# A change to a kernel

A Trainium2 kernel in raw Bass. Each change is traced through the code before it is run; then its result is given, and at the end why.

## The inputs

From the reference program:

~~~python
D_MODEL = 1024
BATCH = 1
SEQ = 512
DEPTH = 2
DEC_BATCH = 8
DEC_SEQ = 4
PAST_LEN = 1024
PAGE_SIZE = 128
N_MIXERS = 2
N_NSA = (DEPTH + 1) // 2
N_ML = DEPTH // 2
NSA_HEADS = 16
NSA_KV_HEADS = 4
NSA_HPG = NSA_HEADS // NSA_KV_HEADS
HEAD_DIM = D_MODEL // NSA_HEADS
CMP_LEN = 32
CMP_STRIDE = 16
CMP_HID = HEAD_DIM
SEL_BLK = 64
SEL_TOPK = 16
WINDOW = 512
Q_BLK = 128
FORCE_BONUS = 1e4
NSA_Q_W = NSA_HEADS * HEAD_DIM
NSA_KV_W = NSA_KV_HEADS * HEAD_DIM
NSA_IN = NSA_Q_W + 6 * NSA_KV_W + 3 * NSA_HEADS
ML_HEADS = 8
ML_DQK = D_MODEL // (2 * ML_HEADS)
ML_DV = D_MODEL // ML_HEADS
ML_CHUNK = 64
ML_QK_W = ML_HEADS * ML_DQK
ML_V_W = ML_HEADS * ML_DV
ML_IN = 2 * ML_QK_W + 2 * ML_V_W + 2 * ML_HEADS
D_FF = 4 * D_MODEL
CONV_W = 3
RMS_EPS = 1e-6
MASK_NEG = -1e30
kernel_name = "nsa_mlstm_hybrid_decode_step"
~~~

The reference program's inputs, by name, type and shape:

~~~text
x_prompt: float32 [1, 512, 1024]
x_sample: float32 [8, 4, 1024]
cache_nsa_kv: float32 [1, 80, 128, 4, 4, 64]
cache_nsa_win: float32 [1, 8, 512, 2, 4, 64]
state_mlstm_C: float32 [1, 8, 8, 128, 64]
state_mlstm_n: float32 [1, 8, 8, 64]
state_mlstm_m: float32 [1, 8, 8]
state_ffn_conv: float32 [2, 8, 2, 8192]
page_table: int32 [8, 8]
norm_g: float32 [2, 4, 1024]
w_nsa_in: float32 [1, 1024, 2608]
w_nsa_out: float32 [1, 1024, 1024]
w_cmp1: float32 [1, 2, 32, 64, 64]
w_cmp2: float32 [1, 2, 64, 64]
cmp_pos: float32 [1, 32, 2, 64]
w_ml_in: float32 [1, 1024, 3088]
b_ml_gate: float32 [1, 2, 8]
ml_head_norm: float32 [1, 1024]
w_ml_out: float32 [1, 1024, 1024]
w_ffn_up: float32 [2, 1024, 8192]
ffn_conv_w: float32 [2, 3, 8192]
ffn_conv_b: float32 [2, 8192]
w_ffn_down: float32 [2, 4096, 1024]
~~~

## The kernel

This version passes the check below. Parts that the changes do not touch are left out, as marked.

~~~python
from contextlib import ExitStack
import concourse.bass as bass
import numpy as np
from concourse import mybir
F32 = mybir.dt.float32
I32 = mybir.dt.int32
ALU = mybir.AluOpType
ACT = mybir.ActivationFunctionType
AX = mybir.AxisListType.X
P = 128
D = 1024
KT = D // P
SEQ = 512
NB, NS = 8, 4
SMP = NB * NS
T = SEQ + SMP
# ... lines 17 to 24 left out
HEADS, GROUPS, HPG, HD = 16, 4, 4, 64
ROWS = NS * HEADS
NCMP, NCMP_P = 63, 31
NSEL = 17
WIN = 512
MLH, DQK, DV = 8, 64, 128
TILES = [(i * P, P) for i in range(SEQ // P)] + [(SEQ, SMP)]
# ... lines 32 to 34 left out
def tables():
# ... lines 36 to 58 left out
    place = np.arange(NCMP)
# ... lines 60 to 144 left out
def trunk(nc, A, O, at, n_const):
    ctx = ExitStack()
    with ctx:
# ... lines 148 to 151 left out
        PS = ctx.enter_context(nc.psum_tensor("PS", [P, 8, 512], F32))
# ... lines 153 to 156 left out
        CONST = sb("CONST", n_const)
# ... lines 158 to 165 left out
        ones = sb("ones", P)
# ... lines 167 to 171 left out
        ARENA = 30900
        arena = sb("arena", ARENA)
        def const(name, dims=None, **kw):
            c, rows, n = at[name]
            ap = CONST[0:rows, c:c + n]
            return ap.rearrange(dims, **kw) if dims else ap
        ident = CONST[:, at["ident"][0]:at["ident"][0] + P]
        def area(start):
            place = [start]
# ... lines 181 to 193 left out
        QT = a(KT * T, "p (n t) -> p n t", n=KT)
# ... lines 195 to 200 left out
        BP = a(8)
# ... lines 202 to 212 left out
        ST = a(4 * 6, "p (s f g) -> p s f g", s=4, f=3)
# ... lines 214 to 246 left out
        YS4 = [[(0, quad(arena[:, u0_ + 16 * HALF:u0_ + 20 * HALF]))],
               [(0, quad(ring[:, SLOT:SLOT + 4 * HALF]))],
               [(0, quad(ring[:, SLOT + 4 * HALF:SLOT + 7 * HALF])),
                (3, quad(arena[:, free0 + 1536:free0 + 1536 + HALF]))],
               [(0, quad(arena[:, free0 + 1536 + HALF:free0 + 1536 + 3 * HALF])),
                (2, quad(CONST[:, P + 1536:P + 1536 + 2 * HALF]))]]
# ... lines 253 to 256 left out
        SI = arena[:, KT * T:KT * T + 1024].rearrange("p (t q) -> p t q", t=8)
        SO = [arena[:, c:c + 1152] for c in (16000, 32 * T)]
        XO = arena[:, 8704:8704 + 5 * D].rearrange("p (i c) -> p i c", i=5)
        YR = arena[:, 4352:4352 + 5 * D].rearrange("p (i c) -> p i c", i=5)
# ... lines 261 to 263 left out
        SELK = [ring[:, (2 + b) * 2048:(3 + b) * 2048].rearrange("p (g c) -> p g c", g=PAGES) for b in range(2)]
# ... lines 265 to 268 left out
        assert s_.place[0] <= 4 * KVW
# ... lines 270 to 279 left out
        SST, SE = s_(12), s_(60)
        GR = PTS[0:48, 0:2, :].rearrange("p s c -> p (s c)")[:, 0:T]
        PCN, AT = arena[:, g_at:g_at + 64], arena[:, g_at + 64:g_at + 64 + P]
        OP = CONST[:, P:P + 256]
        m_ = area(0)
        QM = m_(4 * T, "p (n t) -> p n t", n=4)
        KM = m_(4 * T, "p (n t) -> p n t", n=4)
        VA = m_(5 * MLH * (DV + 1), "p (i h v) -> p i h v", i=5, h=MLH)
        OS = m_(KT * T, "p (k t) -> p k t", k=KT)
        NUM = m_(2 * MLH * (DV + 1), "p (s c h v) -> p s c h v", s=2, c=4, h=2)
        KW = m_(5 * 512, "p (i h d) -> p i h d", i=5, h=MLH)
        r_at = m_.place[0]
        IG, LF, BB, MS_, R1, C1, WI, EM = (m_(T, rows=MLH) for _ in range(8))
        SQH = arena[0:SMP, r_at:r_at + 1024].rearrange("p (h v) -> p h v", h=MLH)
        KB = arena[0:SMP, r_at:r_at + 1024].rearrange("p (s b d) -> p s b d", s=2, b=NB)
# ... lines 295 to 300 stand in the diff
        TK = m_(160, "p (i q h) -> p i q h", i=5, q=4)
        DCB = m_(96, "p (h g) -> p h g", h=MLH)
        CS = m_(8 * (DV + 1), "p (n g v) -> p n g v", n=4, g=2)
        MST = m_(2 * 8 * 8, "p (s q h) -> p s q h", s=2, q=8)
        MSTS = m_(8 * 8, "p (q h) -> p q h", rows=SMP, q=8)
        MP, DC, GB, DCT = m_(12, rows=MLH), m_(12, rows=MLH), m_(2, rows=MLH), m_(8, rows=MLH)
        DD = m_(96, "p (h g) -> p h g", rows=MLH, h=MLH)
        CT0 = m_(MLH * 4 * (DV + 1), "p (h q v) -> p h q v", h=MLH, q=4)
        N0 = m_(512, "p (h d) -> p h d", rows=NB, h=MLH)
        NR = m_(P, rows=SMP)
        C0 = ring[:, 0:4096].rearrange("p (h b d) -> p h b d", h=MLH, b=NB)
        CO = KW[:, 0].rearrange("p (n g) d -> p n g d", g=2)
# ... lines 313 to 318 stand in the diff
        s_par, s_wg, s_w1, s_pt = sem("s_par"), sem("s_wg"), sem("s_w1l"), sem("s_pt")
        s_w = [sem(f"s_ring{i}") for i in range(RING)]
        s_cst, s_xp, s_xe = sem("s_cst"), sem("s_xp"), sem("s_xe")
        s_sq, s_ss, s_rt, s_nrm = sem("s_sq"), sem("s_ss"), sem("s_rt"), sem("s_nrm")
        s_sqz, s_sqx = sem("s_sqz"), sem("s_sqx")
        s_dc, s_gth = sem("s_dc"), sem("s_gth")
# ... lines 325 to 335 left out
        s_mst, s_gte, s_qke, s_ve, s_oe, s_lg, s_row = (
            sem(n) for n in ("s_mst", "s_gte", "s_qke", "s_ve", "s_oe", "s_lg", "s_row"))
        s_sqm, s_tkm, s_tkv, s_ktm, s_kwv, s_rd = (
            sem(n) for n in ("s_sqm", "s_tkm", "s_tkv", "s_ktm", "s_kwv", "s_rd"))
        s_c0, s_c0t, s_c0e, s_c0d, s_qx = (sem(n) for n in ("s_c0", "s_c0t", "s_c0e", "s_c0d", "s_qx"))
        s_ma, s_md1, s_mex, s_md2, s_sn, s_mi1, s_mit, s_md3, s_md4 = (
            sem(n) for n in ("s_ma", "s_md1", "s_mex", "s_md2", "s_sn", "s_mi1", "s_mit", "s_md3", "s_md4"))
# ... lines 343 to 381 left out
        def turn_engines(name):
            kind = name[0]
# ... lines 384 to 406 left out
        def turned(a_, bank):
            for g2 in range(2):
                for l2 in range(2):
                    dst = CT[64 * l2:64 * l2 + 64, a_ % 3].rearrange("p g c j -> p g (c j)")[:, g2:4:2, :]
                    src = PS[64 * g2:64 * g2 + 64, bank, l2:512:2]
                    yield g2, dst, src.rearrange("p (g x) -> p g x", g=2)
        def turned_pair(t, bank):
            for g2 in range(2):
                for l2 in range(2):
                    dst = CT[64 * l2:64 * l2 + 64, t % 3].rearrange("p g c j -> p g (c j)")[:, g2:4:2, :]
                    src = PS[64 * g2:64 * g2 + 64, bank, :].rearrange("p (g j l s) -> p l g j s", g=2, l=2, s=8)
# ... lines 418 to 420 left out
        def head_rows(p, gp, g2, bank):
            rows = slice(64 * g2, 64 * g2 + 64)
            src = PS[rows, bank, gp * P:(gp + 1) * P].rearrange("p (x g h) -> p g h x", g=4, h=HPG)
# ... lines 424 to 484 left out
        def nsa_pe(pe, out_part):
# ... lines 486 to 590 left out
            def turn_keys(n, b, q):
# ... lines 592 to 597 left out
                for j in range(4):
                    src = (SELK[b][:, 4 * (q % 2) + j, (q // 2) * P:(q // 2 + 1) * P] if q < 4
# ... lines 600 to 642 left out
            def peer_sums(p):
                pe.wait_ge(s_pcn, p + 1)
                mm(PS[0:NCMP, 7, P:2 * P], PCN[:, 0:NCMP], const("peers"), start=True, stop=True).then_inc(s_at, 1)
# ... lines 646 to 649 left out
            def turn_window(p):
# ... lines 651 to 659 left out
                tr(PS[0:NCMP, TURN_BANK[k], P:2 * P], SP_[:, 1600:1663], ident).then_inc(s_jp, 1)
            def turn_selected(p):
# ... lines 662 to 670 left out
                tr(PS[0:SMP, TURN_BANK[k], 0:P], SP_[:, 1024:1056], ident).then_inc(s_jp, 1)
# ... lines 672 to 768 left out
        def nsa_act(act):
            copy = nc.scalar.copy
            def gelu(e1):
                act.wait_ge(s_t2, e1 + 1)
                for c in range(2):
                    last = nc.scalar.activation(GL[0:HD, c, :, 0:NCMP], T2[0:HD, c, :, 0:NCMP], ACT.Gelu_apprx_tanh,
                                                bias=BP[0:HD, c:c + 1])
# ... lines 776 to 788 left out
            for p in range(NP + 2):
# ... lines 790 to 805 left out
                if p < NP:
# ... lines 807 to 819 left out
                    for g2 in range(2):
# ... lines 821 to 824 left out
                        nc.scalar.activation(PB[:, u % 6, 0:w], SB[:, u % 4, 0:w], ACT.Exp, scale=-1.0,
                                             bias=ST[:, p % 4, 0, g2:g2 + 1],
# ... lines 827 to 842 left out
            def exps(p, r, br):
                w, c0 = (NCMP, 1056, 544)[br], KC0[br]
                act.wait_ge(s_snm, 3 * p + r + 1)
                nc.scalar.activation(SP_[:, c0:c0 + w], SP_[:, c0:c0 + w], ACT.Exp, scale=-1.0,
                                     bias=SST[:, 4 * br:4 * br + 1],
# ... lines 848 to 857 left out
            def second_batch(n, heads_of):
# ... lines 859 to 872 left out
                for c in range(2):
                    last = nc.scalar.activation(GL[:, c, :, 0:NCMP], T2[:, c, :, 0:NCMP], ACT.Gelu_apprx_tanh,
                                                bias=BP[:, c:c + 1])
# ... lines 876 to 904 left out
        def nsa_dve(dve, chain):
# ... lines 906 to 932 left out
            def biased(p, heads=(0, 1)):
# ... lines 934 to 948 left out
                for g2 in heads:
# ... lines 950 to 954 left out
                    bias = const("negd")[:, (3 - i) * P:512]
# ... lines 956 to 958 left out
            def weighed(p):
# ... lines 960 to 975 left out
                for g2 in range(2):
                    u = 2 * p + g2
                    c = 24 * (n // 4) + 12 * g2 + 3 * (n % 4) + br
                    v.tensor_scalar(PB[:, u % 6, 0:w], PB[:, u % 6, 0:w], st[:, 2, g2:g2 + 1],
                                    G[:, i, c:c + 1], ALU.mult, ALU.mult).then_inc(s_sc, 1)
# ... lines 981 to 1021 left out
            def queries(p):
                if p >= 1:
                    dve.wait_ge(s_sqk, 3 * p)
                for gp in range(2):
                    for g2 in range(2):
# ... lines 1027 to 1029 left out
                        src = QT[rows, 4 * gp:4 * gp + 4, SEQ + 8 * p:SEQ + 8 * p + 8]
# ... lines 1031 to 1079 left out
            def share(p, r, br):
# ... lines 1081 to 1083 left out
                v.tensor_scalar(SP_[:, c0:c0 + w], SP_[:, c0:c0 + w], SST[:, 4 * br + 3:4 * br + 4],
                                GS[:, p, br:br + 1], ALU.mult, ALU.mult).then_inc(s_ssc, 1)
            def sample_front(p):
# ... lines 1087 to 1091 left out
                reduced(SP_[:, 1600:1663], PS[:, 7, 64:64 + NCMP], const("s_cmp"), -FLOOR, 0).then_inc(s_snm, 1)
                fc.link(v.memset(turn[0:1, 1:2], 0.0))
                reduced(SP_[:, 1568:1600], PS[:, 7, 32:64], new, SST[:, 8:9], 2).then_inc(s_snm, 1)
            def sample_shares(p):
# ... lines 1096 to 1098 left out
                v.tensor_scalar(PCN[:, 0:NCMP], SP_[:, 1600:1663], SST[:, 3:4], None, ALU.mult).then_inc(s_pcn, 1)
                dve.wait_ge(s_pcn, p + 1)
                v.tensor_scalar(SP_[:, 1600:1663], PCN[:, 0:NCMP], GS[:, p, 0:1], None, ALU.mult).then_inc(s_ssc, 1)
# ... lines 1102 to 1155 left out
        W129 = DV + 1
        INTER = [(0, 1, 2), (3, 4, 5), (6, 7)]
        OUT_ORDER = [0, 1, 6, 7, 2, 3, 4, 5]
        def out_slot(m):
            return W_MO + (0, 2, 3, 1)[m // 2]
        def turned_heads(k):
# ... lines 1162 to 1167 stand in the diff
            cols = lambda k: w_ml[:, :, k * 256:(k + 1) * 256]
            sp.wait_ge(s_mm, M_DN[0] + 16)
            with nc.allow_non_contiguous_dma(reason="80 gate biases and maxima change places"):
                sp.dma_start(GB, A["b_ml_gate"][0].rearrange("g h -> h g")).then_inc(s_mst, 16)
                sp.dma_start(MP[:, 4:12], A["state_mlstm_m"][0].rearrange("b h -> h b")).then_inc(s_mst, 16)
# ... lines 1173 to 1178 stand in the diff
            for q in range(4):
                sp.dma_start(NR[8 * q:8 * q + 8, :].rearrange("h (b d) -> h b d", b=2),
                             A["state_mlstm_n"][0, 2 * q:2 * q + 2].rearrange("b h d -> h b d")).then_inc(s_c0, 16)
            sp.dma_start(N0.rearrange("b h d -> b (h d)"), A["state_mlstm_n"][0].rearrange("b h d -> b (h d)"))\
# ... lines 1183 to 1190 stand in the diff
            sp.wait_ge(s_cso, 16 * (MLH + 1))
            load(W_MO + 2, outs(1))
            load(W_MO + 3, outs(2))
            sp.wait_ge(s_mm, M_MOG + 16)
            load(W_MO + 1, outs(3))
        def ml_pe(pe, x_sum, z_sum):
            mm, tr = nc.tensor.matmul, nc.tensor.transpose
            col = slice(SEQ, T)
            idn = ident[0:8, 0:8]
# ... lines 1200 to 1219 left out
            def token_columns():
                pe.wait_ge(s_qke, 16)
                pe.wait_ge(s_lg, 7)
                for i, (t0, rows) in enumerate(TILES):
                    for q, row in enumerate((WI, EM, LF, C1)):
                        tr(PS[0:rows, 4, 32 * i + 8 * q:32 * i + 8 * q + 8], row[:, t0:t0 + rows], idn)
                tr(PS[0:NB, 5, 128:136], DC[:, 4:12], idn)
                pe.wait_ge(s_cst2, 1)
                mm(PS[:, 5, 0:96], ones[0:MLH, :], DD.rearrange("p h g -> p (h g)"), start=True, stop=True)\
                    .then_inc(s_tkm, 1)
            def turn_keys(i):
                t0, rows = TILES[i]
                if i >= 2:
                    pe.wait_ge(s_kwv, i - 1)
                for n in range(4):
                    last = tr(PS[0:rows, 6 + i % 2, n * P:(n + 1) * P], KM[:, n, t0:t0 + rows], ident)
                last.then_inc(s_ktm, 1)
            pe.wait_ge(s_gte, 4)
            for m in range(10):
                pr, i = divmod(m, 5)
# ... lines 1240 to 1245 left out
                t0, rows = TILES[i]
                r0 = k0 % RING
                for k in range(KT):
                    if i < 4:
                        last = mm(PS[0:rows, m % 4, :], HT[:, k, t0:t0 + rows], R[:, r0:r0 + 2, k, :],
# ... lines 1251 to 1256 left out
                last.then_inc(s_mm, 1)
                if m == 3:
                    token_columns()
                elif 4 <= m <= 8:
                    turn_keys(m - 4)
# ... lines 1262 to 1285 stand in the diff
                if u % 4 == 0:
                    pe.wait_ge(s_w[k0 % RING], loaded(k0))
                if u >= 2:
                    pe.wait_ge(s_oe, u - 1)
                else:
                    pe.wait_ge(s_tkv, 1)
# ... lines 1292 to 1295 left out
            def intra(u):
                n, c = divmod(u, 4)
                pe.wait_ge(s_md2, scored(u))
                if u:
                    pe.wait_ge(s_md3, u)
                for h2 in range(2):
                    last = mm(PS[:, 3, h2 * W129:(h2 + 1) * W129], SM[:, 0, h2, :], VA[:, c, 2 * n + h2, :],
# ... lines 1303 to 1309 stand in the diff
                    rows = slice(64 * (h % 2), 64 * (h % 2) + 64)
                    c0 = 256 + 32 * (h // 2)
                    last = mm(PS[0:SMP, 6 + h % 2, c0:c0 + 32], KM[rows, h // 2, col], QM[rows, h // 2, col],
                              start=True, stop=True)
                last.then_inc(s_ma, 1)
            def turn_state(j):
                if j == 0:
                    pe.wait_ge(s_c0, 16 * (MLH + 5))
                if j < 2:
                    pe.wait_ge(s_md2, 2)
                else:
                    pe.wait_ge(s_c0e, j - 1)
                if j == 0:
                    last = tr(PS[:, 6, 0:32], NR, ident[0:32, 0:32])
                else:
                    for q in range(4):
                        last = tr(PS[:, 6 + j % 2, q * P:(q + 1) * P],
                                  C0[:, j - 1, 2 * q:2 * q + 2, :].rearrange("p b d -> p (b d)"), ident)
                last.then_inc(s_c0t, 1)
            def state_update(h):
# ... lines 1330 to 1336 left out
                mm(PS[:, 6 + h % 2, :], VA[0:SMP, 4, h, 0:DV], KB[0:SMP, h % 2].rearrange("p b d -> p (b d)"),
                   start=True, stop=True).then_inc(s_cu, 1)
            def sum_update():
                pe.wait_ge(s_cn, 7)
                mm(PS[0:NB, 6, :], const("s_own"), KW[0:SMP, 4].rearrange("p h d -> p (h d)"), start=True, stop=True)\
# ... lines 1342 to 1441 left out
            for m in range(4):
                pe.wait_ge(*((s_md2, scored(15)), (s_md4, 16), (s_mi1, 16), (s_md3, 16))[m])
# ... lines 1444 to 1471 left out
        def ml_act(act, x_squares, root):
            copy = nc.scalar.copy
            def gate_rows(h):
                act.wait_ge(s_mst, 32)
                act.wait_ge(s_mm, M_MG + 1 + 9 * h)
                for g, row in enumerate((IG, LF)):
                    nc.scalar.activation(row[:, half(h)], PS[32 * g:32 * g + MLH, h, 0:HALF], ACT.Identity,
                                         bias=GB[:, g:g + 1]).then_inc(s_gte, 1)
            def query_keys(h, n):
                act.wait_ge(s_mm, M_MG + 2 + 9 * h + n)
                dst = (QM if n < 4 else KM)[:, n % 4, half(h)]
# ... lines 1483 to 1495 left out
            nc.scalar.activation(R1, LF, ACT.Abs).then_inc(s_lg, 1)
            act.wait_ge(s_lg, 1)
            nc.scalar.activation(R1, R1, ACT.Exp, scale=-1.0).then_inc(s_lg, 1)
            act.wait_ge(s_lg, 2)
            nc.scalar.activation(R1, R1, ACT.Ln, bias=ones[0:MLH, 0:1]).then_inc(s_lg, 1)
# ... lines 1501 to 1503 left out
            act.wait_ge(s_row, 1)
            nc.scalar.activation(WI, WI, ACT.Exp).then_inc(s_lg, 1)
            nc.scalar.activation(EM, MS_, ACT.Exp, scale=-1.0).then_inc(s_lg, 1)
            nc.scalar.activation(LF, LF, ACT.Exp).then_inc(s_lg, 1)
            nc.scalar.activation(DC, DC, ACT.Exp).then_inc(s_lg, 1)
            def squares(u):
                n, c = divmod(u, 4)
# ... lines 1511 to 1517 stand in the diff
            def head_root(n):
                act.wait_ge(s_ms, n + 1)
                st = MST[:, n % 2]
                nc.scalar.activation(st[:, 4, :], st[:, 3, :], ACT.Sqrt, bias=eps[:, 0:1], scale=1.0 / DV)\
# ... lines 1522 to 1532 left out
            def sample_rows(g):
                act.wait_ge(s_sn, g + 1)
                bank = (7, 6, 7)[g]
                for j, h in enumerate(INTER[g]):
                    last = nc.scalar.activation((RT, RR)[h // 4][0:SMP, (h % 4) * W129:(h % 4 + 1) * W129],
# ... lines 1538 to 1550 stand in the diff
                    act.wait_ge(s_ma, scored(u))
                    for h2 in range(2):
                        last = nc.scalar.activation(NUM[:, n % 2, c, h2, :], PS[:, 2, h2 * W129:(h2 + 1) * W129], ACT.Copy,
# ... lines 1554 to 1559 stand in the diff
                m, h = divmod(u, 2)
# ... lines 1561 to 1567 stand in the diff
                        state_copy(j)
                elif u == 12:
                    sample_rows(0)
                elif u == 13:
                    sample_rows(1)
# ... lines 1573 to 1580 left out
            nc.scalar.activation(MSTS[:, 4, :], MSTS[:, 3, :], ACT.Sqrt, bias=eps[0:SMP, 0:1], scale=1.0 / DV)\
# ... lines 1582 to 1587 left out
        def ml_dve(dve, chain):
# ... lines 1589 to 1591 left out
            v.memset(VA[:, :, :, DV:W129], 1.0)
# ... lines 1593 to 1598 left out
            chain.link(v.scalar_tensor_tensor(out=LF, in0=LF, scalar=0.0, in1=R1, op0=ALU.min, op1=ALU.subtract))
            chain.link(v.tensor_tensor_scan(BB, EM, LF, 0.0, ALU.mult, ALU.add))
            chain.link(v.tensor_tensor_scan(MS_[:, 0:SEQ], LF[:, 0:SEQ], IG[:, 0:SEQ], 0.0, ALU.add, ALU.max))
            dve.wait_ge(s_mst, 32)
# ... lines 1603 to 1608 left out
            tt(R1, BB, MS_, ALU.subtract)
# ... lines 1610 to 1616 left out
            tt(DC, DC, MP, ALU.add).then_inc(s_row, 1)
            def spread_decays():
                dve.wait_ge(s_lg, 7)
                tt(DD, DC.unsqueeze(1).to_broadcast([MLH, MLH, 12]),
                   ident[0:8, 0:8].unsqueeze(2).to_broadcast([MLH, MLH, 12]), ALU.mult).then_inc(s_cst2, 1)
            def token_columns():
# ... lines 1623 to 1626 left out
                v.tensor_copy(DCT, PS[0:NB, 5, 128:136]).then_inc(s_tkv, 1)
# ... lines 1628 to 1635 left out
                dve.wait_ge(s_tkv, 1)
                dve.wait_ge(s_soo, 160)
            def weighted_keys(i):
                rows = TILES[i][1]
                dve.wait_ge(s_ktm, i + 1)
                tt(KW[0:rows, i], PS[0:rows, 6 + i % 2, :].rearrange("p (h d) -> p h d", h=MLH),
                   TK[0:rows, i, 2, :].unsqueeze(2).to_broadcast([rows, MLH, DQK]), ALU.mult).then_inc(s_kwv, 1)
# ... lines 1643 to 1662 left out
            def sum_add():
                dve.wait_ge(s_c0, 16 * (MLH + 5))
                chain.link(tt(N0, N0, DCT.unsqueeze(2).to_broadcast([NB, MLH, DQK]), ALU.mult))
                dve.wait_ge(s_cu, MLH + 1)
                tt(N0, N0, PS[0:NB, 6, :].rearrange("p (h d) -> p h d", h=MLH), ALU.add).then_inc(s_cn, 1)
            def ratios(st, done):
                chain.link(v.reciprocal(st[:, 2, :], st[:, 0, :]))
                done()
                chain.link(tt(st[:, 3, :], st[:, 1, :], st[:, 2, :], ALU.mult))
                tt(st[:, 3, :], st[:, 3, :], st[:, 2, :], ALU.mult).then_inc(s_ms, 1)
            def scales(st):
                chain.link(v.reciprocal(st[:, 5, :], st[:, 4, :]))
                chain.link(tt(st[:, 6, :], st[:, 5, :], st[:, 2, :], ALU.mult))
            def denominators(n):
                st = MST[:, n % 2]
                d = NUM[:, n % 2].rearrange("p c h v -> p (c h) v")[:, :, DV]
                chain.link(v.scalar_tensor_tensor(out=st[:, 0, :], in0=d, scalar=-1.0, in1=d, op0=ALU.mult, op1=ALU.max))
                by_chunk = st[:, 0, :].rearrange("p (c h) -> p c h", c=4)
                chain.link(tt(by_chunk, by_chunk, TK[:, 0:4, 1, 2 * n:2 * n + 2], ALU.max))
                ratios(st, lambda: dve.wait_ge(s_sqm, 8 * (n + 1)))
            def normed_heads(n):
# ... lines 1684 to 1687 left out
                tt(num, num, st[:, 6, :].unsqueeze(2).to_broadcast([P, 8, DV]), ALU.mult).then_inc(s_hv, 1)
            def gated(n):
                dve.wait_ge(s_mt, n + 1)
                dve.wait_ge(s_mrt, 2 * n + 2)
                for h2 in range(2):
                    v.scalar_tensor_tensor(out=turned_heads(2 * n + h2)[:, 0:SEQ], in0=PS[:, 6 + h2, :],
                                           scalar=HN[:, 2 * n + h2:2 * n + h2 + 1], in1=OS[:, 2 * n + h2, 0:SEQ],
                                           op0=ALU.mult, op1=ALU.mult).then_inc(s_mo, 1)
            def sample_biased():
                dve.wait_ge(s_ma, 2)
# ... lines 1698 to 1704 stand in the diff
                last.then_inc(s_md2, 1)
            def sample_add(g):
                dve.wait_ge(s_sn, 4 + g)
                dve.wait_ge(s_sne, g + 1)
                bank = (6, 7, 4)[g]
                for j, h in enumerate(INTER[g]):
                    num = (RT, RR)[h // 4][0:SMP, (h % 4) * W129:(h % 4 + 1) * W129]
                    last = tt(num, num, PS[0:SMP, bank, j * W129:(j + 1) * W129], ALU.add)
                last.then_inc(s_sna, 1)
            sample_heads = [row[0:SMP, 0:4 * W129].rearrange("p (h v) -> p h v", h=4) for row in (RT, RR)]
            def sample_denominators():
                dve.wait_ge(s_sna, 3)
                dve.wait_ge(s_cu, MLH)
                for r, num in enumerate(sample_heads):
                    d = num[:, :, DV]
                    last = v.scalar_tensor_tensor(out=MSTS[:, 0, 4 * r:4 * r + 4], in0=d, scalar=-1.0, in1=d,
                                                  op0=ALU.mult, op1=ALU.max)
                    for h in range(4):
                        v.tensor_tensor_reduce(out=SQH[:, 4 * r + h, :], in0=num[:, h, 0:DV], in1=num[:, h, 0:DV],
                                               scale=1.0, scalar=0.0, op0=ALU.mult, op1=ALU.add,
# ... lines 1725 to 1727 left out
                chain.link(tt(MSTS[:, 0, :], MSTS[:, 0, :], TK[0:SMP, 4, 1, :], ALU.max))
                ratios(MSTS, lambda: None)
            def sample_normed():
                dve.wait_ge(s_mrt, 9)
                scales(MSTS)
                for r, num in enumerate(sample_heads):
                    last = tt(num[:, :, 0:DV], num[:, :, 0:DV],
                              MSTS[:, 6, 4 * r:4 * r + 4].unsqueeze(2).to_broadcast([SMP, 4, DV]), ALU.mult)
                last.then_inc(s_hv, 1)
            def sample_gated():
                dve.wait_ge(s_mt, 5)
                for h in range(MLH):
# ... lines 1740 to 1755 stand in the diff
                                                      op0=ALU.mult, op1=ALU.add)
# ... lines 1757 to 1766 stand in the diff
                    normed_heads(n - 1)
                elif n and c == 3:
                    gated(n - 1)
                dve.wait_ge(s_mit, u + 1)
                dve.wait_ge(s_mi1, u + 1)
                if c == 0 and n >= 2:
                    dve.wait_ge(s_mt, n - 1)
                num = NUM[:, n % 2, c, :, :]
                ps = PS[:, 3, 0:2 * W129].rearrange("p (h v) -> p h v", h=2)
                if c:
                    tt(num, num, ps, ALU.add).then_inc(s_md3, 1)
                else:
                    v.tensor_copy(num, ps).then_inc(s_md3, 1)
# ... lines 1780 to 1791 left out
            dve.wait_ge(s_md3, 16)
            denominators(3)
            sample_add(2)
            sample_denominators()
            normed_heads(3)
            gated(3)
            sample_normed()
            sample_gated()
# ... lines 1800 to 1816 stand in the diff
                    pool.wait_ge(s_cu, h - 1)
                else:
                    pool.wait_ge(s_kwv, 5)
                g.tensor_tensor(KB[0:SMP, h % 2], KW[0:SMP, 4, h, :].unsqueeze(1).to_broadcast([SMP, NB, DQK]), own,
                                ALU.mult).then_inc(s_kb, 1)
            def decayed(h):
                pool.wait_ge(s_c0t, h + 2)
                g.tensor_tensor(C0[:, h], C0[:, h], DCB[:, h, 4:12].unsqueeze(2).to_broadcast([P, NB, DQK]), ALU.mult)\
                    .then_inc(s_c0d, 1)
            def store(h):
# ... lines 1827 to 1839 stand in the diff
                elif s in (3, 4, 5, 6):
                    if s == 3:
                        pool.wait_ge(s_tkv, 1)
                        pool.wait_ge(s_c0, 16 * (MLH + 5))
# ... lines 1844 to 1874 left out
        def up_blocks(l, g):
            ka, kg = up_slots(l, g)
            c = slice((g % 2) * P, (g % 2) * P + P)
# ... lines 1878 to 1896 left out
        def _(sp):
            def slot(k, src):
# ... lines 1899 to 1901 left out
                sp.dma_start(R[:, r], src).then_inc(s_w[r], 16)
            sp.dma_start(CONST[:, 0:P], A["const"][:, 0:P]).then_inc(s_x, 16)
# ... lines 1904 to 1916 left out
            sp.dma_start(CONST[:, P:n_const], A["const"][:, P:n_const]).then_inc(s_wg, 16)
# ... lines 1918 to 1981 left out
        def _(pe):
# ... lines 1983 to 1985 left out
            def setup():
# ... lines 1987 to 2006 left out
                tr(PS[:, 7, 0:64], RNG[0:64, :], ident[0:64, 0:64]).then_inc(s_xp, 1)
# ... lines 2008 to 2034 left out
                tr(PS[:, 7, 384:512], RCB[:, :], ident).then_inc(s_xp, 1)
# ... lines 2036 to 2190 left out
            def residual_out():
                for n, (i, hf) in enumerate(PIECES):
                    t0, rows = TILES[i]
# ... lines 2194 to 2343 left out
            def turn_piece(n, bank):
                i, hf = PIECES[n]
                t0, rows = TILES[i]
# ... lines 2347 to 2349 left out
            def turn_roots(bank, tiles, done):
                pe.wait_ge(s_rt, summed(7, done))
                for i in tiles:
                    t0, rows = TILES[i]
# ... lines 2354 to 2385 left out
        def _(act):
            copy = nc.scalar.copy
            def setup():
# ... lines 2389 to 2397 left out
                def kept(i, hf):
                    t0, rows = TILES[i]
# ... lines 2400 to 2403 left out
                    else:
                        act.wait_ge(s_xe, XE["h4"])
                        copy(XT[:, :, t0:t0 + rows], PS[:, 2, 0:256].rearrange("p (k t) -> p k t", k=8)).then_inc(s_sq, 1)
# ... lines 2407 to 2474 left out
            def project():
                for n in range(8):
# ... lines 2477 to 2480 left out
                    nc.scalar.activation(halves(QT[:, n, :]), PS[:, 2 * (n % 4):2 * (n % 4) + 2, 0:HALF], ACT.Copy,
                                         scale=const("qscale")[:, n:n + 1]).then_inc(s_qe, 1)
# ... lines 2483 to 2493 left out
            def ffn(l):
                cw = CW[:, :].rearrange("p (l j c) -> p l j c", l=2, j=3)
                cb = CB[:, :].rearrange("p (l c) -> p l c", l=2)
                def newest(g):
                    u = FU * l + g
                    for ag in range(2):
# ... lines 2500 to 2504 left out
                        nc.scalar.activation(CV[:, 2 * (g % 2) + ag, :], U[:, 2 * (g % 2) + ag, 2:562], ACT.Identity,
                                             bias=cb[:, l, n:n + 1], scale=cw[:, l, 2, n:n + 1]).then_inc(s_c1, 1)
# ... lines 2507 to 2579 left out
        def _(dve):
            v = nc.vector
            chain = Chain(dve, s_dc)
            def setup():
# ... lines 2584 to 2593 left out
                def scaled_tile(i):
                    t0, rows = TILES[i]
                    for hf in range(2):
                        dve.wait_ge(s_xp, NORMAL[i] + hf + 1)
                        ps = PS[:, 4 * (i % 2) + 2 + hf, :].rearrange("p (k t) -> p k t", k=4)
# ... lines 2599 to 2616 left out
                v.tensor_tensor(HT[:, :, SEQ:T], PS[:, 2, 256:512].rearrange("p (k t) -> p k t", k=8),
                                NG[:, 0:8].unsqueeze(2).to_broadcast([P, 8, SMP]), ALU.mult).then_inc(s_xe, 1)
# ... lines 2619 to 2644 left out
            def joined_runs(idx, cols, plain=()):
# ... lines 2646 to 2652 left out
                for n, (a_, b_) in enumerate(runs):
                    if a_ in plain:
                        v.scalar_tensor_tensor(out=ZT[:, a_, cols], in0=ZT[:, a_, cols], scalar=gain(idx, a_),
                                               in1=RR[:, cols], op0=ALU.mult, op1=ALU.mult).then_inc(s_dc, 1)
# ... lines 2657 to 2664 left out
            def scaled(idx, h, ks=range(KT)):
                for k in ks:
                    v.scalar_tensor_tensor(out=HT[:, k, half(h)], in0=XT[:, k, half(h)], scalar=gain(idx, k),
                                           in1=RR[:, half(h)], op0=ALU.mult, op1=ALU.mult).then_inc(s_nrm, 1)
# ... lines 2669 to 2772 left out
            def ffn(l):
# ... lines 2774 to 2817 left out
                def gated(g):
# ... lines 2819 to 2825 left out
                    tt(y[:, SEQ:T].rearrange("p (b s) -> p b s", b=NB),
                       ca[:, 512:560].rearrange("p (b s) -> p b s", b=NB)[:, :, 2:6],
                       cg[:, 512:560].rearrange("p (b s) -> p b s", b=NB)[:, :, 2:6], ALU.mult).then_inc(s_y, 1)
# ... lines 2829 to 2848 left out
                def pair_out(cp):
                    c = 4 * l + cp
                    p1, q7, q5 = P1T[0], Q7T[0], P1T[1]
                    ps = lambda j: PS[:, (7 * cp + j) % 8, 0:HALF]
                    z1, z2 = ZT[:, 2 * cp, :], ZT[:, 2 * cp + 1, :]
                    dve.wait_ge(s_da, 3 * c + 3)
                    tt(z1[:, 0:HALF], p1, ps(1), add).then_inc(s_de, 1)
                    dve.wait_ge(s_dp, 6 * c + 6)
                    tt(p1, p1, ps(5), add).then_inc(s_de, 1)
# ... lines 2858 to 2863 left out
                    tt(z1[:, HALF:T], p1, ps(2), add).then_inc(s_de, 1)
                    dve.wait_ge(s_mm, M_DN[l] + 4 * cp + 4)
                    tt(z2[:, 0:HALF], q7, ps(6), add).then_inc(s_de, 1)
                    dve.wait_ge(s_de, 7 * c + 7)
                    dve.sem_inc(s_z, 2)
                def last_pair(h):
                    c, p1, q7 = 3, P1T[1], Q7T[1]
                    ps = lambda j: PS[:, (7 * 3 + j) % 8, 0:HALF]
                    z1, z2 = ZT[:, 6, :], ZT[:, 7, :]
                    if h == 0:
                        dve.wait_ge(s_da, 3 * c + 1)
                        dve.wait_ge(s_dp, 6 * c + 2)
                        tt(z1[:, 0:HALF], p1, ps(1), add).then_inc(s_de, 1)
                        dve.wait_ge(s_dp, 6 * c + 4)
                        tt(p1, p1, ps(5), add).then_inc(s_de, 1)
# ... lines 2879 to 2883 left out
                        tt(z2[:, 0:HALF], q7, ps(6), add).then_inc(s_de, 1)
                        dve.wait_ge(s_dp, 6 * c + 6)
                        tt(p1, p1, ps(2), add).then_inc(s_de, 1)
                    else:
                        dve.wait_ge(s_mm, M_DN[0] + FD)
                        tt(z2[:, HALF:T], q7, ps(4), add).then_inc(s_de, 1)
                        dve.wait_ge(s_de, 7 * c + 5)
                        tt(z1[:, HALF:T], p1, ps(4), add).then_inc(s_de, 1)
# ... lines 2892 to 2906 left out
            def finish():
# ... lines 2908 to 2910 left out
                for n, (i, hf) in enumerate(PIECES):
# ... lines 2912 to 2920 left out
                    v.scalar_tensor_tensor(out=y, in0=PS[0:rows, bank, :], scalar=RS[1][0:rows, i:i + 1], in1=y,
                                           op0=ALU.mult, op1=ALU.add).then_inc(s_nrm, 1)
# ... lines 2923 to 3035 left out
~~~

## The check

Each version is built for the chip and then run in the instruction-level simulator with its race detector on. The run must end, and the outputs must be finite and agree with the reference within bounds. A version can fail by a data race, a semaphore race, a deadlock, NaN or inf, wrong values, a read of memory that it has not written, or a refusal by the build. The simulator fills memory that was never written with NaN and refuses most reads of bytes that still belong to an earlier tile.

## Change 1, to the kernel above

~~~diff
--- before.py
+++ after.py
@@ -295,6 +295,7 @@
         EXS = arena[0:SMP, r_at + 2 * T:r_at + 2 * T + 256].rearrange("p (h t) -> p h t", h=MLH)
         SMS = arena[0:SMP, r_at + 2 * T + 256:r_at + 2 * T + 512].rearrange("p (h t) -> p h t", h=MLH)
         QX = arena[:, r_at + 6 * T:r_at + 6 * T + 1024].rearrange("p (h q t) -> p h q t", h=MLH, q=4)
+        rd_at = m_.place[0]
         RD = m_(512, "p (s c) -> p s c", rows=MLH, s=2)
         EX = m_(512, "p (s h t) -> p s h t", s=2, h=2)
         SM = m_(512, "p (s h t) -> p s h t", s=2, h=2)
@@ -313,6 +314,9 @@
         SQ5 = OS
         def squared(idx):
             return SQ5 if idx in (5, 6) else SQ
+        RB = [CONST[:, P + 1024 * b:P + 1024 * (b + 1)].rearrange("p (h t) -> p h t", h=2) for b in range(2)]
+        SQJ = [arena[:, rd_at:rd_at + 256].rearrange("p (h v) -> p h v", h=2), SM[:, 1]]
+        rsc = nc.dram_tensor("decay_scratch", (MLH, T), F32, kind="Internal").ap()
         gsc = nc.dram_tensor("gate_scratch", (SMP, 48), F32, kind="Internal").ap()
         xsc = nc.dram_tensor("residual_scratch", (T, D), F32, kind="Internal").ap()
         s_x, s_x1, s_x2, s_x3 = sem("s_x"), sem("s_x1"), sem("s_x2"), sem("s_x3")
@@ -1162,6 +1166,8 @@
             return (QM if k % 2 == 0 else KM)[:, k // 2, :]
         def scored(u):
             return u + 2 if u else 1
+        def opened(u):
+            return u + 1 if u < 2 else u + 2
         def ml_loads(sp):
             def load(k, src):
                 sp.dma_start(R[:, k % RING], src).then_inc(s_w[k % RING], 16)
@@ -1173,6 +1179,14 @@
             for k in range(10):
                 sp.wait_ge(s_mm, freed(W_ML + k - RING))
                 load(W_ML + k, cols(k))
+            def decay_rows(n):
+                src = rsc[2 * n:2 * n + 2, 0:SEQ].unsqueeze(0).to_broadcast([P, 2, SEQ])
+                sp.dma_start(RB[n % 2], src).then_inc(s_mst, 16)
+            sp.wait_ge(s_row, 1)
+            sp.dma_start(rsc[:, :], R1).then_inc(s_mst, 16)
+            sp.wait_ge(s_mst, 48)
+            decay_rows(0)
+            decay_rows(1)
             sp.wait_ge(s_mm, M_MV + 10)
             for h in range(MLH):
                 sp.dma_start(C0[:, h], A["state_mlstm_C"][0, :, h].rearrange("b v d -> v b d")).then_inc(s_c0, 16)
@@ -1183,8 +1197,12 @@
                 .then_inc(s_c0, 16)
             sp.wait_ge(s_mm, M_MOG + 4)
             load(W_ML + 12, cols(10))
+            sp.wait_ge(s_rd, 5)
+            decay_rows(2)
             sp.wait_ge(s_mm, M_MOG + 8)
             load(W_ML + 13, cols(11))
+            sp.wait_ge(s_rd, 9)
+            decay_rows(3)
             outs = lambda m: w_mo[:, :, m * 256:(m + 1) * 256]
             sp.wait_ge(s_mm, M_MOG + 12)
             load(W_MO, outs(0))
@@ -1262,24 +1280,20 @@
             def front(u):
                 n, c = divmod(u, 4)
                 toks = slice(c * P, (c + 1) * P)
-                pe.wait_ge(s_rd, scored(u))
                 if u == 0:
                     pe.wait_ge(s_ve, 10)
                     pe.wait_ge(s_kwv, 5)
                 else:
                     pe.wait_ge(s_md2, scored(u - 1))
                     pe.wait_ge(s_md4, u)
-                mm(PS[:, 0, 0:256], ones[0:MLH, :], RD[:, (scored(u) - 1) % 2, :], start=True, stop=True)
                 for h2 in range(2):
                     rows = slice(64 * h2, 64 * h2 + 64)
-                    mm(PS[:, h2, 256:384], KM[rows, n, toks], QM[rows, n, toks], start=True, stop=True)
+                    mm(PS[:, h2, 384:512], KM[rows, n, toks], QM[rows, n, toks], start=True, stop=True)
                 if c:
                     pe.wait_ge(s_mi1, u)
                     mm(PS[:, 2, 0:2 * W129], QM[:, n, toks], CS[:, n, :, :], start=True, stop=True)
-                for h2 in range(2):
-                    last = mm(PS[64 * h2:64 * h2 + 64, 1, 0:W129], KW[:, c, 2 * n + h2, :], VA[:, c, 2 * n + h2, :],
-                              start=True, stop=True)
-                last.then_inc(s_ma, 1)
+                mm(PS[:, 1, 0:2 * W129], KW[:, c, 2 * n:2 * n + 2, :].rearrange("p h d -> p (h d)"),
+                   VA[:, c, 2 * n:2 * n + 2, :], start=True, stop=True).then_inc(s_ma, 1)
             def gate_half(u):
                 m, h = divmod(u, 2)
                 k0 = W_ML + (8, 9, 12, 13)[m // 2]
@@ -1303,7 +1317,7 @@
                               start=True, stop=True)
                 last.then_inc(s_mit, 1)
             def sample_scores():
-                pe.wait_ge(s_rd, 2)
+                pe.wait_ge(s_rd, 1)
                 mm(PS[0:SMP, 6, 0:256], ones[0:MLH, 0:SMP], RD[:, 1, :], start=True, stop=False)
                 mm(PS[0:SMP, 6, 0:256], C1[:, col], idn.unsqueeze(2).to_broadcast([8, 8, SMP]), start=False, stop=True)
                 for h in range(MLH):
@@ -1511,7 +1525,7 @@
                 act.wait_ge(s_md3, u + 1)
                 if u >= 2:
                     act.wait_ge(s_sqm, 2 * (u - 1))
-                junk = (EX, SM)[u % 2][:, 1]
+                junk = SQJ[u % 2]
                 for h2 in range(2):
                     nc.scalar.activation(junk[:, h2, :], NUM[:, n % 2, c, h2, 0:DV], ACT.Square,
                                          accum_out=MST[:, n % 2, 1, 2 * c + h2:2 * c + h2 + 1]).then_inc(s_sqm, 1)
@@ -1538,13 +1552,20 @@
                                                 PS[0:SMP, bank, j * W129:(j + 1) * W129], ACT.Copy,
                                                 scale=TK[0:SMP, 4, 0, h:h + 1])
                 last.then_inc(s_sne, 1)
+            def decays(u):
+                n, c = divmod(u, 4)
+                act.wait_ge(s_rd, u + 2)
+                if u == 0:
+                    act.wait_ge(s_tkv, 1)
+                for h2 in range(2):
+                    last = nc.scalar.activation(EX[:, u % 2, h2, :], EX[:, u % 2, h2, :], ACT.Exp,
+                                                bias=TK[:, c, 3, 2 * n + h2:2 * n + h2 + 1])
+                last.then_inc(s_mex, 1)
+            decays(0)
             for u in range(16):
                 n, c = divmod(u, 4)
-                act.wait_ge(s_md1, scored(u))
-                for h2 in range(2):
-                    last = nc.scalar.activation(EX[:, 0, h2, :], EX[:, 0, h2, :], ACT.Exp,
-                                                bias=TK[:, c, 3, 2 * n + h2:2 * n + h2 + 1])
-                last.then_inc(s_mex, 1)
+                if u < 15:
+                    decays(u + 1)
                 if c:
                     if n >= 2:
                         act.wait_ge(s_mt, n - 1)
@@ -1554,6 +1575,8 @@
                                                     scale=TK[:, c, 0, 2 * n + h2:2 * n + h2 + 1])
                     last.then_inc(s_mi1, 1)
                 else:
+                    if u:
+                        act.wait_ge(s_md3, u)
                     act.sem_inc(s_mi1, 1)
                 if u:
                     squares(u - 1)
@@ -1561,7 +1584,7 @@
                 act.wait_ge(s_mm, M_MOG + u + 1)
                 copy(OS[:, m, half(h)], PS[:, 4 + u % 2, 0:HALF]).then_inc(s_oe, 1)
                 if u == 0:
-                    act.wait_ge(s_md1, 2)
+                    act.wait_ge(s_md1, 1)
                     nc.scalar.activation(EXS, EXS, ACT.Exp).then_inc(s_mex, 1)
                 elif u in (2, 3, 4, 5):
                     for j in ((0, 1), (2, 3), (4, 5, 6), (7, 8))[u - 2]:
@@ -1698,7 +1721,7 @@
                 tt(EXS, PS[0:SMP, 6, 0:256].rearrange("p (h t) -> p h t", h=MLH),
                    const("s_causal").unsqueeze(1).to_broadcast([SMP, MLH, SMP]), ALU.add).then_inc(s_md1, 1)
             def sample_weights():
-                dve.wait_ge(s_mex, 2)
+                dve.wait_ge(s_mex, 3)
                 for h2 in range(2):
                     last = tt(SMS[:, h2:8:2, :], EXS[:, h2:8:2, :],
                               PS[0:SMP, 6 + h2, 256:384].rearrange("p (h t) -> p h t", h=4), ALU.mult)
@@ -1740,16 +1763,18 @@
                     v.scalar_tensor_tensor(out=turned_heads(h)[:, SEQ:T], in0=PS[:, 5, 32 * h:32 * h + 32],
                                            scalar=HN[:, h:h + 1], in1=OS[:, h, SEQ:T],
                                            op0=ALU.mult, op1=ALU.mult).then_inc(s_mo, 1)
-            causal = const("causal").unsqueeze(1).to_broadcast([P, 2, P])
             for u in range(16):
                 n, c = divmod(u, 4)
                 dve.wait_ge(s_ma, scored(u))
-                tt(EX[:, 0], PS[:, 0, 0:256].rearrange("p (h t) -> p h t", h=2), causal, ALU.add).then_inc(s_md1, 1)
+                dve.wait_ge(s_mex, opened(u))
+                if u:
+                    dve.wait_ge(s_mit, u)
+                tt(SM[:, 0], EX[:, u % 2], PS[:, 0:2, 384:512], ALU.mult).then_inc(s_md2, 1)
                 if c:
                     dve.wait_ge(s_md4, u)
                 for h2 in range(2):
                     rows = slice(64 * h2, 64 * h2 + 64)
-                    ps = PS[rows, 1, 0:W129]
+                    ps = PS[rows, 1, h2 * W129:(h2 + 1) * W129]
                     if c:
                         last = v.scalar_tensor_tensor(out=CS[rows, n, h2, :], in0=CS[rows, n, h2, :],
                                                       scalar=DCB[rows, 2 * n + h2, c:c + 1], in1=ps,
@@ -1757,10 +1782,6 @@
                     else:
                         last = v.tensor_copy(CS[rows, n, h2, :], ps)
                 last.then_inc(s_md4, 1)
-                dve.wait_ge(s_mex, scored(u))
-                if u:
-                    dve.wait_ge(s_mit, u)
-                tt(SM[:, 0], EX[:, 0], PS[:, 0:2, 256:384], ALU.mult).then_inc(s_md2, 1)
                 if n and c == 0:
                     denominators(n - 1)
                 elif n and c == 1:
@@ -1800,17 +1821,18 @@
             dve.wait_ge(s_mlo, 80)
         def ml_pool(pool):
             g = nc.gpsimd
-            def rows_spread(w):
-                if w >= 2:
-                    pool.wait_ge(s_ma, w - 1)
-                if w == 1:
-                    n, t0, hs, k = SMP, SEQ, slice(0, 8), 8
-                else:
-                    hp, c = divmod(max(w - 1, 0), 4)
-                    n, t0, hs, k = P, c * P, slice(2 * hp, 2 * hp + 2), 2
-                g.tensor_tensor(RD[:, w % 2, :].rearrange("p (h t) -> p h t", h=k),
-                                R1[:, t0:t0 + n].unsqueeze(1).to_broadcast([MLH, k, n]),
-                                ident[0:8, hs].unsqueeze(2).to_broadcast([MLH, k, n]), ALU.mult).then_inc(s_rd, 1)
+            def rows_spread():
+                g.tensor_tensor(RD[:, 1, :].rearrange("p (h t) -> p h t", h=MLH),
+                                R1[:, SEQ:T].unsqueeze(1).to_broadcast([MLH, MLH, SMP]),
+                                ident[0:8, 0:8].unsqueeze(2).to_broadcast([MLH, MLH, SMP]), ALU.mult).then_inc(s_rd, 1)
+            causal = const("causal").unsqueeze(1).to_broadcast([P, 2, P])
+            def masked_rows(u):
+                n, c = divmod(u, 4)
+                if c == 0:
+                    pool.wait_ge(s_mst, 48 + 16 * max(n + 1, 2))
+                if u >= 2:
+                    pool.wait_ge(s_md2, scored(u - 2))
+                g.tensor_tensor(EX[:, u % 2], RB[n % 2][:, :, c * P:(c + 1) * P], causal, ALU.add).then_inc(s_rd, 1)
             own = const("s_own").unsqueeze(2).to_broadcast([SMP, NB, DQK])
             def spread(h):
                 if h >= 2:
@@ -1827,13 +1849,14 @@
                 pool.wait_ge(s_cn, h + 1)
                 pool.dma_start(O["mlstm_C_sample"][0, :, h].rearrange("b v d -> v b d"), C0[:, h]).then_inc(s_cso, 16)
             pool.wait_ge(s_row, 1)
-            rows_spread(0)
-            rows_spread(1)
+            rows_spread()
             with nc.allow_non_contiguous_dma(reason="72 maxima change places"):
                 pool.dma_start(O["mlstm_m_sample"][0].rearrange("b h -> h b"), MS_[:, SEQ + NS - 1:T:NS]).then_inc(s_mlo, 16)
                 pool.dma_start(O["mlstm_m_prompt"][0].rearrange("b h -> h b"), MS_[:, SEQ - 1:SEQ]).then_inc(s_mlo, 16)
-            for s in range(15):
-                rows_spread(s + 2)
+            masked_rows(0)
+            masked_rows(1)
+            for s in range(14):
+                masked_rows(s + 2)
                 if s == 1:
                     spread(0)
                     spread(1)
~~~

### Trace

1. Hunks in order.
 - `rd_at` names the column of `RD`.
 - `RB` puts two [128,2,512] buffers in `CONST[:, 128:2176]`. `SQJ` is the 256 columns at `rd_at`, plus `SM[:,1]`. `rsc` is a DRAM scratch [8,544].
 - `opened(u)` is new.
 - `ml_loads` stores `R1` to `rsc`, then broadcasts head pairs into `RB`, all counted on `s_mst`.
 - `front` drops the decay matmul, moves scores to columns 384:512 and merges two state matmuls into `PS[:,1,0:258]`.
 - `sample_scores` waits `s_rd` 1; `squares` uses `SQJ`.
 - ACT gains `decays(u)`, one step ahead, and a wait `s_md3,u` before its bare `sem_inc(s_mi1,1)`. The EXS wait becomes `s_md1` 1.
 - DVE waits for `s_mex` 3 in `sample_weights`. It loses the causal add and moves the score product before the state update.
 - Pool replaces sixteen spreads by `masked_rows`, counted on `s_rd`.

2. Are the new buffers disjoint? From `m_`: QM and KM end at 4352, VA at 9512, OS at 13864, NUM at 15928, and KW at 18488, which is `r_at`. Eight rows of 544 end at 22840, which is `rd_at`. RD is 22840:23352, EX runs to 23864, SM to 24376. `SQJ[0]` is 22840:23096, which is `RD[:,0]`. The only surviving spread writes `RD[:,1]` at 23096:23352. `intra` reads `SM[:,0]`, not `SM[:,1]`. No overlap.

3. Does `RB` destroy a constant still needed? It covers CONST columns 128 to 2175. The layout `at` is left out, so the place of `causal` and `s_own` is not visible. `OP` and `YS4` already reuse columns there. No fault can be rested on this.

4. Is `R1` complete when DMA'd? SP waits `s_row` 1, incremented by the DC add that follows `tt(R1, BB, MS_, ALU.subtract)`. Pool consumes `R1` on that same count. `rsc` is read only after `s_mst` 48, reached by 32 from the gate loads plus the store. DVE's own `s_mst` 32 wait precedes `s_row`, so the store cannot fill the first two loads' count. Both DRAM accesses are ordered. The broadcast source repeats elements and the destination does not, which is legal for a DMA.

5. EX counts. `rows_spread` makes `s_rd` 1 and `masked_rows(u)` makes it u+2, which is exactly what `decays(u)` awaits. `s_mex` goes: decays(0) 1, decays(1) 2, EXS 3, decays(2) 4. `opened` gives 1, 2, 4, and 17 for u=15, all matching. The sample's wait of 3 matches. `masked_rows(2)` waits `s_md2` 1, the u=0 product. `masked_rows(3)` waits 3, the u=1 product after the sample's 2. `masked_rows(15)` waits scored(13)=15, the u=13 product. Each slot is read before reuse.

6. PE and PSUM. Scores at 384:512 do not overlap 0:258 in bank 1. Each matmul is its own start/stop group, so the second start clears no sum still accumulating. The merged product is 128 stationary columns by 258 moving columns, within a bank. The state reads take rows 0:64, columns 0:129, and rows 64:128, columns 129:258: the two diagonal blocks. `front(u+1)` waits `s_md2` scored(u) and `s_md4` u+1, so both DVE reads have finished. Bank 0 loses its decay output; nothing in the changed loop reads it.

7. Does the moved product stall the loop? DVE u waits `s_ma`, `s_mex` and `s_mit,u`. The last is `intra(u-1)`, which needs the preceding `s_md2` and `s_md3`. DVE has issued those in iteration u-1. ACT's `decays(u+1)` needs masked_rows(u+1), which needs the product u-1, whose own decay was issued one ACT iteration earlier. No cycle appears in the printed waits.

8. The ACT bare increment: at u=4, could it overtake the u=3 activation's `s_mi1`? `act.wait_ge(s_md3, 4)` follows DVE iteration 3, which waited `s_mi1` 4. At u=8 and 12 the same line applies, and `squares(u-1)` needed that count immediately afterwards anyway. The added wait closes it.

9. `RB` reuse. Pair 0 is read by masked_rows(0..3), ending at `s_rd` 5; `decay_rows(2)` waits 5. Pair 1 is read by 4..7, ending at 9; `decay_rows(3)` waits 9. The old data is protected.

10. Which `s_mst` increments meet the readers? After 48, pairs 0 and 1 are both in flight, and `max(n + 1, 2)` demands 80, so the total identifies both. For u=8, the wait is 48+16*3 = 96, meant for `decay_rows(2)`. Does anything hold `decay_rows(3)` until (2) has landed? Between them SP has only `s_mm` M_MOG+8, the ring load, and `s_rd` 9. `masked_rows(7)` supplies 9 after waiting only 80 on `s_mst` (at u=4); its other wait is `s_md2` for u=5. Gate half 7 likewise does not use pair 2. The first instruction dependent on 96 is masked_rows(8), which raises `s_rd` to 10, one more than SP requires.

11. Follow the schedule: `s_mst` is 80, pair 2 is in flight, masked_rows(7) ends, SP issues pair 3. Both now add 16 to the same semaphore. Early increments of pair 3 can fill the count to 96, and Pool may read `RB[0]` while pair 2 still writes it. Shared issue on SP does not close this: the Trainium skill's DMA page says completion is not FIFO per issuing engine, and that two DMAs in flight sharing a semaphore can satisfy a wait through the later one's increments. Time between them is long, yet nothing orders them. The final wait of 112 at u=12 is the full total and is sound.

12. SP progress: `s_rd` 5 needs only the u=1 product, and 9 needs the u=5 product. Loads W_ML+12 and W_ML+13 are issued before those respective waits. C0 loads are issued before both. No hang follows from the printed code.

13. Weighing: layouts, EX rotation, PSUM reuse and the ACT increment close. The open place is `pool.wait_ge(s_mst, 96)`, which the increment of either pair 2 or pair 3 can meet. A data race on `RB[0]` is its consequence, but the ambiguous wait comes first. The forecast is a semaphore race; the remaining doubt is whether the detector treats DMAs of one queue as ordered.

Verdict before the run: it fails with a semaphore race (chance of passing: 36 in 100).

### Result

The version failed with a data race.

~~~text
RaceCondition: Single-core race (core 0)
READ(arena) without proper synchronization with prior op WRITE(arena) which is DVE instruction #1986, but this READ is only synchronized with DVE instructions through #1985.
Prior Instruction I-17155 : DVE TensorTensor wait:S[s_mi1]>=4 out=[dt.float32@arena_set+14638:[[30900, 128], [1, 258]]] in=[dt.float32@arena_set+14638:[[30900, 128], [1, 258]], dt.float32@PS_set+1536:[[4096, 128], [1, 258]]] op=AluOpType.add  update:S[s_md3]++1
Current Instruction I-17162 : DVE TensorScalarPtr out=[dt.float32@arena_set+25664:[[30900, 128], [1, 8]]] in=[dt.float32@arena_set+13992:[[30900, 128], [129, 8]], -1, dt.float32@arena_set+13992:[[30900, 128], [129, 8]]] op0=AluOpType.mult reverse0=False op1=AluOpType.max reverse1=False apply_transpose=False is_tensor_scalar_addr=False is_scalar_tensor_tensor=True is_tensor_tensor_scan=False negate_second_output=False  update:S[s_dc]++1
~~~

## Trying a fix

DVE #1986 adds into `NUM` slot 0, chunk 3: column 14638 is 13864 + 3*258. It raises `s_md3` to 4 at u=3. At u=4 `denominators(0)` reads column 128 of every 129 from 13864 with no wait that covers it. `s_ma` and `s_mit` lead back only to the `s_md2` and `s_md4` of u=3 and to `s_md3` 3, all earlier. Formerly `s_mex` waited for the DVE add that raised `s_md1` after #1986; the change removed that add and so the round trip. DVE must wait for `s_md3` u before `denominators(n - 1)`; the tail already waits for 16. Placed there, the wait spares the score product. Separately, step 11's ambiguous `s_mst` 96 needs pair 2 landed before SP issues pair 3.

~~~diff
--- before.py
+++ after.py
@@ -1203,4 +1203,5 @@
             load(W_ML + 13, cols(11))
             sp.wait_ge(s_rd, 9)
+            sp.wait_ge(s_mst, 96)
             decay_rows(3)
             outs = lambda m: w_mo[:, :, m * 256:(m + 1) * 256]
@@ -1784,4 +1785,5 @@
                 last.then_inc(s_md4, 1)
                 if n and c == 0:
+                    dve.wait_ge(s_md3, u)
                     denominators(n - 1)
                 elif n and c == 1:
~~~

At u=4, 8 and 12 the count u comes from the DVE's own previous iteration, so the new wait always ends and covers all four `NUM` chunks. On SP, 96 is 80 plus pair 2, already issued, so it ends too and makes pair 3's increment follow the counted ones. What remains is that left-out DVE or Pool lines may also have leaned on the removed round trip, or that `RB` covers a live constant. The printed uses favour a pass. Chance of passing: 77 in 100.

The patched version passed the check.

The pass confirms that with both waits the check reports nothing more; it tests neither hunk alone, and the patched version was not run on a chip. The `s_md3` wait cures the reported race by waiting, before the read, for the writer's own count. The `s_mst` wait cures step 11's ambiguity, which no run had reported, and gives up the overlap of pair 3's load with pair 2's. A separate semaphore for pair 3 could serve instead.

## Why change 1 failed

On VectorE a same-engine read-after-write needs an explicit drain or a wait that covers the write; the Trainium skill's VectorE page says the DRAIN after every op is not enough. Before the change, the causal add, ACT's exp and DVE's later wait supplied it. The page adds that one intervening DVE op removed the measured staleness. At least three stand here, the product and two copies, so a chip would likely be unharmed; that was not run.

The trace in hindsight. No step visited `denominators(n - 1)`. Step 7 examined the moved product only for a stall. It also said that DVE had issued both counts in iteration u-1, but the `s_md3` count that `intra(u-1)` needs is u-1, raised in iteration u-2, so `s_mit,u` does not cover the latest `NUM` write. Its last reason is off by one as well: `decays(u - 1)` is issued two ACT iterations before `decays(u + 1)`, not one, which leaves its finding of no cycle as it was. No step listed the ordering that went with the deleted `tt(EX[:, 0], ...)` and the later `s_mex` wait. Step 8 found that ACT's `s_md3` 4 wait orders the bare increment, without asking whether DVE receives it before its read; `dve.wait_ge(s_mi1, u + 1)` is too late. The printed `dve.wait_ge(s_md3, 16)` before `denominators(3)` showed the needed form.

Step 13 ranked the `s_mst` wait first, although that concerns u=8 and the reported read occurs at u=4. Steps 10 and 11 hold: pair 3's increment was ordered neither after Pool's wait for 96 nor after pair 2's increments. No run reported that fault. In the patched version SP waits for 96 before it issues pair 3, so pair 3's increments follow those that Pool counts.

To carry over. When a change deletes an instruction whose semaphore went out to another engine and back, or lets that other engine run ahead, check which earlier writes the round trip ordered for later reads on the first engine.
